# A change to a kernel

A Trainium2 kernel in raw Bass. Each change is traced through the code before it is run; then its result is given, and at the end why.

## The inputs

From the reference program:

~~~python
D_MODEL = 1024
BATCH = 1
SEQ = 512
DEPTH = 2
DEC_BATCH = 8
DEC_SEQ = 1
PAST_LEN = 512
PAGE_SIZE = 128
HEAD_DIM = 64
HEADS_PER_GROUP = 8
DIL_WINDOWS = (128, 512, 2048)
DIL_RATES = (1, 4, 16)
N_DIL = len(DIL_WINDOWS)
ATTN_BLOCK = 128
ATTN_SCALE = HEAD_DIM ** -0.5
ROT_DIM = HEAD_DIM // 4
ROPE_THETA = 500000.0
ATTN_WIDTH = HEADS_PER_GROUP * HEAD_DIM
QKV_COLS = 3 * N_DIL * ATTN_WIDTH
CONV_CH = D_MODEL // 4
CONV_WIDTH = 31
IN_COLS = QKV_COLS + 2 * CONV_CH
MIX_OUT = ATTN_WIDTH + CONV_CH
POOL_WINDOWS = (2, 4, 8, 16)
POOL_GROUPS = len(POOL_WINDOWS)
POOL_CH = D_MODEL // POOL_GROUPS
POOL_PREFIX = max(POOL_WINDOWS) - 1
N_EXPERTS = 16
N_EXPERT_GROUPS = 4
EXPERTS_PER_GROUP = N_EXPERTS // N_EXPERT_GROUPS
TOP_K = 2
D_EXPERT = 256
N_EVEN = (DEPTH + 1) // 2
N_ODD = DEPTH // 2
DN_ALPHA = (2.0 * DEPTH) ** 0.25
DN_BETA = (8.0 * DEPTH) ** -0.25
LN_EPS = 1e-5
kernel_name = 'hybrid_dilated_conv_pool_moe_decoder_step'
~~~

The reference program's inputs, by name, type and shape:

~~~text
x_prompt: float32 [1, 512, 1024]
x_sample: float32 [8, 1, 1024]
cache_attn_w128: float32 [1, 8, 128, 2, 8, 64]
cache_attn_w512: float32 [1, 8, 512, 2, 8, 64]
cache_attn_w2048: float32 [1, 8, 512, 2, 8, 64]
state_conv: float32 [1, 8, 30, 256]
state_pool: float32 [1, 8, 15, 1024]
w_in: float32 [1, 1024, 5120]
b_in: float32 [1, 5120]
conv_w: float32 [1, 31, 256]
conv_b: float32 [1, 256]
conv_ln_g: float32 [1, 256]
conv_ln_b: float32 [1, 256]
w_out: float32 [1, 768, 1024]
pool_w: float32 [1, 4, 256, 256]
pool_b: float32 [1, 4, 256]
pool_scale: float32 [1, 1024]
ln_mix_g: float32 [2, 1024]
ln_mix_b: float32 [2, 1024]
ln_ffn_g: float32 [2, 1024]
ln_ffn_b: float32 [2, 1024]
router_w: float32 [1024, 16]
router_bias: float32 [16]
moe_w1: float32 [2, 16, 1024, 256]
moe_w3: float32 [2, 16, 1024, 256]
moe_w2: float32 [2, 16, 256, 1024]
~~~

## The kernel

This version passes the check below. Parts that the changes do not touch are left out, as marked.

~~~python
import math
from contextlib import ExitStack
import concourse.bass as bass
import numpy as np
from concourse import mybir
F32 = mybir.dt.float32
I32 = mybir.dt.int32
ALU = mybir.AluOpType
ACT = mybir.ActivationFunctionType
AX = mybir.AxisListType.X
P = 128
D, SEQ, NS = 1024, 512, 8
PT = SEQ // P
NT = PT + 1
KT = D // P
NG, NH, HD = 3, 8, 64
AW = NH * HD
NPAIR = NH // 2
QKV = 3 * NG * AW
CC, CW = 256, 31
RATES = (1, 4, 16)
SCALE = HD ** -0.5
NEG = -1e30
NE, DE = 16, 256
TOK = SEQ + NS
ALPHA = 4.0 ** 0.25
# ... lines 27 to 29 left out
def rows_of(t):
    return P if t < PT else NS
# ... lines 32 to 35 left out
def constants():
# ... lines 37 to 56 left out
    sel = np.zeros((P, NPAIR, P), np.float32)
# ... lines 58 to 85 left out
        before = np.where(p - P > j - w, 1.0 / w, 0.0)[:, 0:16]
# ... lines 87 to 96 left out
class Chain:
    def __init__(self, engine, sem):
        self.engine, self.sem, self.n = engine, sem, 0
    def link(self, ins):
        self.n += 1
        ins.then_inc(self.sem, 1)
        self.engine.wait_ge(self.sem, self.n)
class Chip:
    pass
def bank(k, i, n=1):
    return k.ps[:, i * 512:(i + n) * 512]
def cst(k, name, rows=P):
    a, n = WHERE[name]
    return k.cst[0:rows, a:a + n]
def project_and_attend(k, st):
    nc, A = k.nc, k.A
    sb = lambda name, shape, dt=F32: st.enter_context(nc.sbuf_tensor(name, shape, dt))
# ... lines 114 to 118 left out
    bias = sb("b_in_chunk", [P, 2, 512])
# ... lines 120 to 122 left out
    V = k.w2a[:].rearrange("p s c (a n) -> p s (c a) n", a=2)
# ... lines 124 to 126 left out
    S = sb("scores", [P, 2, 512])
# ... lines 128 to 131 left out
    sem = k.sem
# ... lines 133 to 139 left out
    v_out = [sem(f"v_out{g}") for g in range(NG)]
# ... lines 141 to 150 left out
    turn = [u for u, (c, t) in enumerate(units) if c % 3 < 2 and t < PT]
# ... lines 152 to 156 left out
    for g in range(NG):
        for t in range(PT):
            nh = 2 if g == 0 else 4
            for h0 in range(0, NH, 2 * nh):
                for odd in range(2):
# ... lines 162 to 168 stand in the diff
        step_of.append(at)
        at += 1
    batch_at = {s: i for i, s in enumerate(step_of)}
    STEPS = step_of[-1] + 3
# ... lines 173 to 202 left out
    def _(sp):
# ... lines 204 to 220 left out
        for t in range(NT):
            if t >= 2:
                sp.wait_ge(x_turned, t - 1)
            src = A["x_prompt"][0, t * P:(t + 1) * P] if t < PT else A["x_sample"][:, 0]
# ... lines 225 to 227 left out
        kept = []
        for g, cache in enumerate((A["cache0"], A["cache1"], A["cache2"])):
            L = cache.shape[2]
            drop = 1 if g < 2 else 0
            for n in range(NS):
                src = cache[0, n, drop:L].rearrange("s w h e -> s (w h e)")
# ... lines 234 to 240 left out
    def _(pe):
        ident = cst(k, "ident")
        pe.wait_ge(k.cst_in, 64)
        for cc in range(2):
# ... lines 245 to 258 left out
        def project(u):
            c, t = units[u]
            if t == 0:
                n = c + 1
                pe.wait_ge(w_in[n % 2], 32 * (n // 2 + 1) - (16 if n % 2 == 0 else 0))
            if u == 0:
                pe.wait_ge(conv_taken, 4)
            if u >= 2:
                pe.wait_ge(proj_taken, u - 1)
            R = rows_of(t)
            for kk in range(KT):
                last = pe.matmul(bank(k, u % 2)[0:R], tile_cols(kk, c // 3, t), W[:, (c + 1) % 2, kk],
                                 start=kk == 0, stop=kk == KT - 1)
            last.then_inc(proj_done, 1)
        def turn_qk(u):
# ... lines 274 to 277 left out
            src = qk[:, 2 * (units[u][0] % 3) + qk_no[u] % 2]
# ... lines 279 to 346 left out
    def _(act):
# ... lines 348 to 351 left out
        for t in range(NT):
            R = rows_of(t)
            act.wait_ge(x_turned, t + 1)
            for hh in range(2):
                src = bank(k, 2 * (t % 2) + hh).rearrange("p (k c) -> p k c", c=P)[:, :, 0:R]
# ... lines 357 to 369 left out
        def softmax(i):
# ... lines 371 to 375 left out
            for n, h in enumerate(heads):
                cols = slice((n * nb + b0) * P, (n + 1) * nb * P)
                last = act.activation(PR[:, i % 2, cols], S[:, i % 2, cols], ACT.Exp,
                                      bias=k.nm[:, g, t, h:h + 1], scale=SCALE,
# ... lines 380 to 410 left out
    def _(dve):
        ch = Chain(dve, k.dve_chain)
        ch.n = k.dve_n
        def take(u):
            c, t = units[u]
            R = rows_of(t)
            dve.wait_ge(proj_done, u + 1)
            kind, g = c % 3, c // 3
            if t == PT:
                dst = smp[:, kind, g]
            elif kind == 2:
                dst = V[:, g % 2, t]
                if g == 2:
                    dve.wait_ge(pv_done, first[1])
                    dve.wait_ge(v_out[0], v_total[0])
            else:
                i = qk_no[u]
                dst = qk[:, 2 * kind + i % 2]
                if i >= 2:
                    j = turn_no[[x for x in turn if units[x][0] % 3 == kind][i - 2]]
                    dve.wait_ge(qk_turned, j + 1)
                    if kind == 1 and kcount[i - 2]:
                        dve.wait_ge(kout[i % 2], kcount[i - 2])
            dve.tensor_tensor(dst, bank(k, u % 2)[0:R], bias[0:R, c % 2], ALU.add).then_inc(proj_taken, 1)
# ... lines 435 to 451 left out
        def keep_o(i):
# ... lines 453 to 457 left out
            src = bank(k, 6).rearrange("p (j c) -> p j c", c=P)
# ... lines 459 to 465 left out
        def tap(w):
            for cc in range(2):
                src, dst = k.glu[:, cc, w:w + SEQ], k.conv[:, cc, 0:SEQ]
# ... lines 469 to 487 left out
    def _(pool):
        ch = Chain(pool, k.pool_chain)
        ch.n = k.pool_n
# ... lines 491 to 494 left out
        for u in range(NU):
# ... lines 496 to 499 left out
            if kind < 2:
                row = smp[:, kind, g] if t == PT else qk[:, 2 * kind + qk_no[u] % 2]
# ... lines 502 to 515 left out
            if t == PT:
                src = smp[:, kind, g]
                if kind == 0:
                    pool.dma_start(k.q_scr[:, g], src).then_inc(smp_out, 16)
                else:
                    pool.dma_start(k.kv_scr[:, g, kind - 1], src).then_inc(smp_out, 16)
                    L = new_s[g].shape[2]
# ... lines 523 to 526 left out
            elif kind:
                i = g * PT + t
                src = qk[:, 2 + i % 2] if kind == 1 else V[:, g % 2, t]
# ... lines 530 to 538 left out
def merge_and_convolve(k, st):
    nc, A, sem = k.nc, k.A, k.sem
    sb = lambda name, shape, dt=F32: st.enter_context(nc.sbuf_tensor(name, shape, dt))
    NK2 = 32 + NG
    mT = sb("neg_maxT", [NH, NG, SEQ])
    lT = sb("exp_sumsT", [NH, NG, SEQ])
    mm = sb("merge_min", [NH, SEQ])
    ll = sb("merge_sum", [NH, SEQ])
    part = sb("merge_part", [P, 2, NG, SEQ])
    NI = 4
    kv = k.w13a[:, 0].rearrange("p (i g) c -> p i g c", g=2)
    kve = k.w2a[0:NK2, 0].rearrange("p a (b c) -> p (a b) c", b=2)
    qb = sb("q_broadcast", [P, NI, 2, AW])
    qe = sb("q_broadcast_last", [NK2, NI, AW])
    S = sb("sample_scores", [P, NG, NS * NH])
    PRS = sb("sample_probs", [NS * NH, 2 * P + NK2])
    small = sb("sample_small", [NS * NH, 4])
    PT_ = sb("sample_probsT", [P, NG, NS * NH])
    onec = sb("sample_rows", [P, NS, NS])
    orow = sb("sample_out", [NS, AW])
# ... lines 559 to 561 left out
    crow = sb("conv_out_rows", [P, CC])
    grow = sb("glu_out_rows", [30, 2, CC])
    lng = sb("conv_ln", [P, 2, CC])
    stats = sb("conv_stats", [P, 2, 8])
    y = sb("conv_rows_y", [P, 2, CC])
    k_in = [sem(f"k_cached{i}") for i in range(NI)]
    v_in = [sem(f"v_cached{i}") for i in range(NI)]
# ... lines 569 to 575 stand in the diff
    c_turned, c_kept, c_var, c_pow, c_lin, c_act, c_back, c_backk = (sem(n) for n in (
        "conv_turned", "conv_kept", "conv_var", "conv_rstd", "conv_lin", "conv_silu", "conv_back", "conv_back_kept"))
    st_turned, st_kept, g_turned, g_kept, out2, ones_in = (sem(n) for n in (
        "state_turned", "state_kept", "glu_turned", "glu_kept", "stage2_out", "sample_rows_in"))
    caches = (A["cache0"], A["cache1"], A["cache2"])
    def keep_heads(copy, dst, bank0):
        for g in range(NG):
# ... lines 583 to 588 left out
    def _(sp):
        sp.dma_start(lng[:, 0], A["conv_ln_g"][0].partition_broadcast(P)).then_inc(st_in, 16)
        sp.dma_start(lng[:, 1], A["conv_ln_b"][0].partition_broadcast(P)).then_inc(st_in, 16)
        for i in range(2):
            sp.dma_start(strow[:, i], A["state_conv"][0, 4 * i:4 * i + 4].rearrange("n w c -> (n w) c")
                         ).then_inc(st_in, 16)
        for which in range(2):
            for n in range(NS):
                i = n % NI
                done = (k_in, v_in)[which][i]
                if which == 0 and n >= NI:
                    sp.wait_ge(s_ready, 2 * (n - NI + 1))
                if which == 1 and n < NI:
                    sp.wait_ge(s_ready, 2 * (NS - NI + n + 1))
                if which == 1 and n >= NI:
                    sp.wait_ge(vprod, n - NI + 1)
                    sp.wait_ge(vprod_d, 2 * (n - NI + 1))
                for g in range(2):
                    src = caches[g][0, n].rearrange("s w h e -> s w (h e)")[:, which]
                    if g:
                        src = src.rearrange("(i r) c -> r i c", r=RATES[g])[0]
                    sp.dma_start(kv[:, i, g], src).then_inc(done, 16)
                src = caches[2][0, n].rearrange("s w h e -> s w (h e)")[:, which]
                sp.dma_start(kve[0:32, i], src.rearrange("(i r) c -> r i c", r=RATES[2])[0]).then_inc(done, 16)
                sp.dma_start(kve[32:NK2, i], k.kv_scr[n, :, which]).then_inc(done, 16)
                if which == 0:
# ... lines 615 to 621 stand in the diff
                sp.dma_start(k.h[:, 0:PT], A["x_prompt"][0].rearrange("(t p) d -> p t d", p=P)).then_inc(k.x_again_in, 16)
                sp.dma_start(k.h[0:NS, PT], A["x_sample"][:, 0]).then_inc(k.x_again_in, 16)
        sp.dma_start(A["s_conv"][0, :, 0:CW - 2], A["state_conv"][0, :, 1:CW - 1]).then_inc(out2, 16)
        sp.wait_ge(g_kept, 2)
# ... lines 626 to 629 left out
    def _(pe):
        ident = cst(k, "ident")
        for j, src in enumerate((k.nm, k.sums)):
# ... lines 633 to 636 left out
        for cc in range(2):
# ... lines 638 to 640 left out
        pe.wait_ge(st_in, 64)
        for cc in range(2):
            for i in range(2):
                last = pe.transpose(bank(k, 7)[:, cc * 256 + i * 120:cc * 256 + (i + 1) * 120],
                                    strow[:, i, cc * P:(cc + 1) * P], ident[0:120, 0:120])
        last.then_inc(st_turned, 1)
        pe.wait_ge(m_kept, 6)
        pe.wait_ge(g_kept, 2)
        pe.wait_ge(st_kept, 1)
        def conv_row(t):
            R = rows_of(t)
# ... lines 652 to 658 stand in the diff
            R = rows_of(t)
            pe.wait_ge(c_act, t + 1)
# ... lines 661 to 705 stand in the diff
    def _(act):
        act.wait_ge(m_turned, 1)
        keep_heads(act.copy, lT, 3)
        act.wait_ge(g_turned, 1)
        act.copy(grow[:, 0], bank(k, 6)[0:30, 0:CC]).then_inc(g_kept, 1)
        act.copy(grow[0:NS, 1], bank(k, 6)[0:NS, CC:2 * CC]).then_inc(g_kept, 1)
        act.wait_ge(e_neg, 1)
        act.activation(mT[:], mT[:], ACT.Exp).then_inc(e_exp, 1)
        for t in range(NT):
            R = rows_of(t)
            act.wait_ge(c_lin, t + 1)
            if t >= 2:
# ... lines 718 to 727 stand in the diff
        ch = Chain(dve, k.dve_chain)
        ch.n = k.dve_n
        dve.wait_ge(m_turned, 1)
        keep_heads(dve.tensor_copy, mT, 0)
# ... lines 732 to 736 left out
        def sample_conv():
            for cc in range(2):
                last = dve.tensor_tensor(stT[:, cc], stT[:, cc], k.taps[:, cc:cc + 1, 0:CW - 1].to_broadcast([P, NS, CW - 1]),
                                         ALU.mult)
            ch.link(last)
            ch.link(dve.tensor_reduce(ssum[:], stT[:], AX, ALU.add))
            for cc in range(2):
                last = dve.scalar_tensor_tensor(out=ssum[:, cc], in0=k.glu_s[:, cc], scalar=k.taps[:, cc, CW - 1:CW],
                                                in1=ssum[:, cc], op0=ALU.mult, op1=ALU.add)
            ch.link(last)
            for cc in range(2):
                last = dve.tensor_scalar(k.conv[:, cc, SEQ:TOK], ssum[:, cc], k.taps[:, cc, CW:CW + 1], None, ALU.add)
            last.then_inc(st_kept, 1)
        def merge_shift():
            ch.link(dve.tensor_tensor(mm[:], mT[:, 0], mT[:, 1], ALU.min))
            ch.link(dve.tensor_tensor(mm[:], mm[:], mT[:, 2], ALU.min))
            for g in range(NG):
                last = dve.tensor_tensor(mT[:, g], mm[:], mT[:, g], ALU.subtract)
            last.then_inc(e_neg, 1)
        def merge_weights():
            dve.wait_ge(e_exp, 1)
            ch.link(dve.tensor_tensor(lT[:], lT[:], mT[:], ALU.mult))
            ch.link(dve.tensor_tensor(ll[:], lT[:, 0], lT[:, 1], ALU.add))
            ch.link(dve.tensor_tensor(ll[:], ll[:], lT[:, 2], ALU.add))
            ch.link(dve.reciprocal(ll[:], ll[:]))
            for g in range(NG):
                last = dve.tensor_tensor(lT[:, g], mT[:, g], ll[:], ALU.mult)
            last.then_inc(f_ready, 1)
# ... lines 765 to 771 stand in the diff
            dve.wait_ge(c_pow, t + 1)
            if t:
                dve.wait_ge(c_act, t)
            ch.link(dve.tensor_scalar(crow[0:R], row, stats[0:R, t % 2, 6:7], stats[0:R, t % 2, 0:1],
                                      ALU.subtract, ALU.mult))
            dve.engine_nop().then_inc(c_kept, 1)
            ch.link(dve.tensor_tensor(crow[0:R], crow[0:R], lng[0:R, 0], ALU.mult))
            dve.tensor_tensor(crow[0:R], crow[0:R], lng[0:R, 1], ALU.add).then_inc(c_lin, 1)
        def sample_scores(n):
            i = n % NI
            dve.wait_ge(k_in[i], 7 * 16 * (n // NI + 1))
            ch.link(dve.tensor_tensor(qe[:, i], kve[:, i], qe[:, i], ALU.mult))
            dve.wait_ge(prod, n + 1)
            dve.tensor_reduce(S[:, 0:2, n * NH:(n + 1) * NH], qb[:, i].rearrange("p g (h e) -> p g h e", e=HD), AX,
# ... lines 786 to 837 stand in the diff
    def _(pool):
        pool.memset(onec[:], 0.0).then_inc(ones_in, 1)
        pool.wait_ge(ones_in, 1)
        for n in range(NS):
            pool.memset(onec[:, n, n:n + 1], 1.0).then_inc(ones_in, 1)
        def times_q(n):
            i = n % NI
            pool.wait_ge(k_in[i], 7 * 16 * (n // NI + 1))
            pool.tensor_tensor(qb[:, i], kv[:, i], qb[:, i], ALU.mult).then_inc(prod, 1)
        def rstd(t):
# ... lines 848 to 858 stand in the diff
            pool.wait_ge(v_in[i], 4 * 16 * (n // NI + 1))
            pool.wait_ge(s_ready, 2 * NS)
            if n >= NI:
                pool.wait_ge(v_summed, n - NI + 1)
            w = PT_[:, 0, n * NH:(n + 1) * NH].unsqueeze(2).to_broadcast([P, NH, HD])
            pool.tensor_tensor(qb[:, i, 0].rearrange("p (h e) -> p h e", e=HD),
                               kv[:, i, 0].rearrange("p (h e) -> p h e", e=HD), w, ALU.mult).then_inc(vprod, 1)
class RowNorm:
    def __init__(self, k, st, name, g_dram, b_dram):
        self.k, self.name, self.g_dram, self.b_dram = k, name, g_dram, b_dram
        sb = lambda n, shape: st.enter_context(k.nc.sbuf_tensor(f"{name}_{n}", shape, F32))
        self.gb = sb("gain_shift", [P, 2, D])
        self.stats = sb("stats", [P, NT, 16])
        (self.gb_in, self.var, self.rstd, self.shift, self.normed, self.scaled, self.done) = (
            k.sem(f"{name}_{n}") for n in ("gain_in", "var", "rstd", "shift", "normed", "scaled", "done"))
    def load(self, sp):
        sp.dma_start(self.gb[:, 0], self.g_dram.partition_broadcast(P)).then_inc(self.gb_in, 16)
        sp.dma_start(self.gb[:, 1], self.b_dram.partition_broadcast(P)).then_inc(self.gb_in, 16)
    def moments(self, dve, ch, t):
        R, s = rows_of(t), self.stats
        for hh in range(2):
# ... lines 880 to 887 left out
        R, s = rows_of(t), self.stats
# ... lines 889 to 891 left out
        R, s, h = rows_of(t), self.stats, self.k.h
# ... lines 893 to 896 left out
        R, h = rows_of(t), self.k.h
# ... lines 898 to 902 left out
        R, h = rows_of(t), self.k.h
# ... lines 904 to 907 left out
class Router:
    def __init__(self, k, st, l):
        self.k, self.l = k, l
        sb = lambda n, shape, dt=F32: st.enter_context(k.nc.sbuf_tensor(f"route{l}_{n}", shape, dt))
# ... lines 912 to 914 left out
        self.LG = sb("logits", [P, NT, NE])
        self.sc, self.sel, self.tmp = sb("scores", [P, NT, NE]), sb("selection", [P, NT, NE]), sb("tmp", [P, NT, NE])
        self.pairs, self.grp, self.gw = sb("pairs", [P, NT * 4, 6]), sb("groups", [P, NT, 4]), sb("group_pick", [P, NT, 4])
        self.oh, self.A = sb("one_hot", [P, 2, NT, NE]), sb("chosen", [P, NT, NE])
# ... lines 919 to 933 left out
    def turn(self, pe, t, done):
        k, R = self.k, rows_of(t)
        pe.wait_ge(done, t + 1)
        if t:
            pe.wait_ge(self.kept, 2 * t)
        for kk in range(KT):
            last = pe.transpose(bank(k, 4 + kk // 4)[:, (kk % 4) * P:(kk % 4) * P + R],
                                k.h[0:R, t, kk * P:(kk + 1) * P], cst(k, "ident", R)[:, 0:R])
        last.then_inc(self.turned, 1)
    def keep(self, engine_copy, wait, t, half):
        k, R = self.k, rows_of(t)
        wait(self.turned, t + 1)
        src = bank(k, 4 + half).rearrange("p (k c) -> p k c", c=P)[:, :, 0:R]
        engine_copy(self.hT[:, 4 * half:4 * half + 4, t * P:t * P + R], src).then_inc(self.kept, 1)
    def logits(self, pe, t):
        k, R = self.k, rows_of(t)
        pe.wait_ge(self.kept, 2 * (t + 1))
        if t == 0:
            pe.wait_ge(self.w_in, 32)
        for kk in range(KT):
            last = pe.matmul(bank(k, 7)[0:R, t * NE:(t + 1) * NE], self.hT[:, kk, t * P:t * P + R], self.rw[:, kk],
                             start=kk == 0, stop=kk == KT - 1)
        last.then_inc(self.lg, 1)
# ... lines 957 to 1078 left out
        for dst, src in ((k.put[l], self.T), (k.get[l], f[:, 1])):
# ... lines 1080 to 1082 left out
def project_out(k, st):
    nc, A, sem = k.nc, k.A, k.sem
    wo = k.wo
    norm = RowNorm(k, st, "mixnorm0", A["ln_mix_g"][0], A["ln_mix_b"][0])
    route = Router(k, st, 0)
    mixed, taken, stored = (sem(n) for n in ("mixed0", "mixed0_taken", "h0_stored"))
    block = st.enter_context(nc.Block())
    @block.sync
# ... lines 1091 to 1121 stand in the diff
    def _(act):
        for t in range(NT):
            norm.normalise(act, t)
            route.keep(act.copy, act.wait_ge, t, 0)
        route.act(act)
    @block.vector
# ... lines 1128 to 1143 stand in the diff
            if t >= 2:
                route.keep(dve.tensor_copy, dve.wait_ge, t - 2, 1)
        route.dve(dve, ch)
        k.dve_n = ch.n
    @block.gpsimd
    def _(pool):
        for t in range(NT + 1):
            if t < NT:
                norm.power(pool, t)
            if t:
                norm.offset(pool, t - 1)
NW = 4
def load_expert(k, sp, l, slot, e, done):
    A = k.A
    w13, w2 = (k.w13a, k.w2a) if slot < 2 else (k.w13b, k.w2b)
    slot %= 2
# ... lines 1160 to 1167 stand in the diff
    sb = lambda name, shape, dt=F32: st.enter_context(nc.sbuf_tensor(f"moe{l}_{name}", shape, dt))
    XG, XT = sb("rows", [P, NW, D]), sb("rowsT", [P, KT, P])
    HS, G, GT = sb("silu", [P, DE]), sb("gated", [P, DE]), sb("gatedT", [P, 2, P])
    Y = sb("results", [P, NW, D])
    gi, pi = sb("get_column", [P, NW], I32), sb("put_column", [P, NW], I32)
    sem = lambda n: k.sem(f"moe{l}_{n}")
    got, put = [sem(f"got{i}") for i in range(NW)], [sem(f"put{i}") for i in range(NW)]
    (cleared, columns, fetches, stores, x_turned, x_kept, h_done, silu_done, g_ready, g_turned, gT_kept, y_done, y_kept) = (
        sem(n) for n in ("cleared", "columns", "fetches", "stores", "x_turned", "x_kept", "h_done", "silu_done", "g_ready", "g_turned", "gT_kept",
                         "y_done", "y_kept"))
# ... lines 1178 to 1217 left out
    def _(pe):
        ident = cst(k, "ident")
# ... lines 1220 to 1430 left out
class Combine:
    def __init__(self, k, st, l):
# ... lines 1433 to 1435 left out
        self.scaled, self.joined = k.sem(f"join{l}_scaled"), k.sem(f"join{l}_joined")
    def load(self, sp, t):
        R = rows_of(t)
        if t >= 2:
            sp.wait_ge(self.joined, t - 1)
# ... lines 1441 to 1443 left out
    def scale(self, act, t):
        h = self.k.h[0:rows_of(t), t]
        act.mul(h, h, ALPHA).then_inc(self.scaled, 1)
    def join(self, dve, ch, t):
        R, k = rows_of(t), self.k
        dve.wait_ge(self.y_in[t % 2], 32 * (t // 2 + 1))
        dve.wait_ge(self.scaled, t + 1)
        for j in range(2):
# ... lines 1452 to 1454 left out
            if j == 0:
                ch.link(last)
        last.then_inc(self.joined, 1)
        dve.wait_ge(self.joined, t + 1)
def pool_mixer(k, st):
# ... lines 1460 to 1472 stand in the diff
            for t in range(2):
                join.load(sp, t)
            norm.load(sp)
            sp.dma_start(band[:], A["consts"][:, NCONST:].rearrange("p (g c) -> p g c", c=BAND)).then_inc(s_in, 16)
# ... lines 1477 to 1488 stand in the diff
            for t in range(NT):
                R = rows_of(t)
                pe.wait_ge(norm.done, t + 1)
                if t >= 2:
                    pe.wait_ge(kept, 2 * (t - 1))
                for kk in range(KT):
                    cols = slice(kk * P, (kk + 1) * P)
# ... lines 1496 to 1507 left out
                last.then_inc(pooled, 1)
        def keep(copy, wait, t, half):
            R = rows_of(t)
            wait(pooled, t + 1)
            src = bank(k, 2 * (t % 2) + half).rearrange("p (k c) -> p k c", c=P)[:, :, 0:R]
# ... lines 1513 to 1535 left out
        def _(pool):
            for t in range(NT + 1):
                if t < NT:
                    norm.power(pool, t)
                if t:
                    norm.offset(pool, t - 1)
# ... lines 1542 to 1568 stand in the diff
                pe.wait_ge(biased, t - 1)
            for g in range(4):
                for c in range(2):
                    last = pe.matmul(bank(k, 2 * (t % 2) + g // 2)[0:R, (g % 2) * 256:(g % 2 + 1) * 256],
                                     dT[:, 2 * g + c, t * P:t * P + R], pw[:, g, c], start=c == 0, stop=c == 1)
            last.then_inc(mixed, 1)
# ... lines 1575 to 1585 left out
    def _(act):
        for t in range(NT):
            norm1.normalise(act, t)
            route.keep(act.copy, act.wait_ge, t, 0)
        route.act(act)
    @block.vector
# ... lines 1592 to 1598 stand in the diff
                dve.wait_ge(mixed, t + 1)
                if t >= 2:
                    dve.wait_ge(joined, t - 1)
                dve.tensor_tensor(tmp[0:R, t % 2], k.ps[0:R, 1024 * (t % 2):1024 * (t % 2) + D], vec[0:R, 0], ALU.add
                                  ).then_inc(biased, 1)
            if 1 <= t <= NT:
                R = rows_of(t - 1)
                h = k.h[0:R, t - 1]
                dve.wait_ge(scaled, t)
                dve.scalar_tensor_tensor(out=h, in0=h, scalar=ALPHA, in1=tmp[0:R, (t - 1) % 2], op0=ALU.mult, op1=ALU.add
                                         ).then_inc(joined, 1)
                dve.wait_ge(joined, t)
                norm1.moments(dve, ch, t - 1)
            if 2 <= t <= NT + 1:
                norm1.gain(dve, t - 2)
            if t >= 3:
                route.keep(dve.tensor_copy, dve.wait_ge, t - 3, 1)
        route.dve(dve, ch)
# ... lines 1617 to 1623 stand in the diff
                pool.wait_ge(biased, t + 1)
                pool.tensor_tensor(tmp[0:R, t % 2], tmp[0:R, t % 2], vec[0:R, 1], ALU.mult).then_inc(scaled, 1)
            if 1 <= t <= NT:
                norm1.power(pool, t - 1)
            if t >= 2:
                norm1.offset(pool, t - 2)
def finish(k, st):
    nc, A = k.nc, k.A
    join = Combine(k, st, 1)
    norm = RowNorm(k, st, "ffnnorm1", A["ln_ffn_g"][1], A["ln_ffn_b"][1])
    stored = k.sem("y_stored")
    block = st.enter_context(nc.Block())
    @block.sync
    def _(sp):
# ... lines 1638 to 1641 left out
        for t in range(NT):
            sp.wait_ge(norm.done, t + 1)
            dst = A["y_prompt"][0, t * P:(t + 1) * P] if t < PT else A["y_sample"][:, 0]
            sp.dma_start(dst, k.h[0:rows_of(t), t]).then_inc(stored, 16)
        sp.wait_ge(stored, 16 * NT)
# ... lines 1647 to 1654 left out
        ch = Chain(dve, k.dve_chain)
        ch.n = k.dve_n
# ... lines 1657 to 1669 left out
def program(nc, A, stages=9):
    with ExitStack() as top:
        k = Chip()
        k.nc, k.A, k.top = nc, A, top
# ... lines 1674 to 1682 left out
        k.sem = lambda name: top.enter_context(nc.semaphore(name))
        sb = lambda name, shape, dt=F32: top.enter_context(nc.sbuf_tensor(name, shape, dt))
        k.ps = top.enter_context(nc.psum_tensor("banks", [P, 8 * 512], F32))
        k.cst = sb("constants", [P, NCONST])
# ... lines 1687 to 1690 left out
        k.n_ahead = (2, NW)
# ... lines 1692 to 1694 left out
        k.w_moe = [[k.sem(f"experts{l}_in{i}") for i in range(NW)] for l in range(2)]
# ... lines 1696 to 1700 left out
        k.wo_in, k.x_again_in = k.sem("w_out_in"), k.sem("x_again_in")
        k.dve_chain, k.pool_chain, k.act_chain = k.sem("dve_chain"), k.sem("pool_chain"), k.sem("act_chain")
        k.dve_n = k.pool_n = k.act_n = 0
        k.sem = stage_sem
        with ExitStack() as mid:
            msb = lambda name, shape, dt=F32: mid.enter_context(nc.sbuf_tensor(name, shape, dt))
            k.oT = msb("oT", [P, NG, NPAIR, SEQ])
# ... lines 1708 to 1716 left out
            k.mixT = msb("mixT", [P, 6, TOK])
# ... lines 1718 to 1745 left out
def kernel(**inputs):
# ... lines 1747 to 1750 left out
    arrays, A = {}, {}
    for name in _INS:
        a = _np.ascontiguousarray(inputs[name])
        arrays[f"in_{name}"] = a
        A[_SHORT.get(name, name)] = nc.dram_tensor(f"in_{name}", a.shape, F32, kind="ExternalInput").ap()
    arrays["in_consts"] = CONST
    A["consts"] = nc.dram_tensor("in_consts", CONST.shape, F32, kind="ExternalInput").ap()
    for name, shape in _OUTS:
        A[name] = nc.dram_tensor(f"out_{name}", shape, F32, kind="ExternalOutput").ap()
# ... lines 1760 to 1762 left out
~~~

## The check

Each version is built for the chip and then run in the instruction-level simulator with its race detector on. The run must end, and the outputs must be finite and agree with the reference within bounds. A version can fail by a data race, a semaphore race, a deadlock, NaN or inf, wrong values, a read of memory that it has not written, or a refusal by the build. The simulator fills memory that was never written with NaN and refuses most reads of bytes that still belong to an earlier tile. The race detector takes semaphore waits and drains, with what follows from them, as order. Queue order serves between TensorE's matmuls and transposes, except in the row-tile case below; on another engine it does not order a compute instruction's write after an earlier compute instruction's read, whatever the distance. It also counts as data races, when nothing orders them, two engines on one PSUM bank and 32-partition quadrant, reads included; two matmuls from different row tiles of one tiling mode into one bank and quadrant; and two Pool instructions in which different Q7 cores both read or both write the same 16 partitions, the cores being counted from each operand's start partition. A wait on an engine's compute instruction covers its earlier compute instructions. Most reads of SBUF or PSUM bytes last written under another tensor's name are refused, padding included.

## Change 1, to the kernel above

~~~diff
--- before.py
+++ after.py
@@ -162,7 +162,7 @@
                     batches.append((g, t, list(range(h0 + odd, h0 + 2 * nh, 2)), 2 if g == 0 else 1))
     first = {g: next(i for i, b in enumerate(batches) if b[0] == g) for g in range(NG)}
     U0 = 4
-    ready_step = lambda g: U0 + 15 * (g + 1) + 2
+    ready_step = lambda g: U0 + 3 * NT * g + 2 * NT + 2
     step_of, at = [], 0
     for b in batches:
         at = max(at, ready_step(b[0]))
@@ -569,7 +569,8 @@
     st_in = sem("state_in")
     prod, s_ready, s_turned, sp_ready, sp_turned, spT = (sem(n) for n in (
         "k_times_q", "s_scored", "s_scores_turned", "s_probs_ready", "s_probs_turned", "s_probsT_ready"))
-    vprod_d = sem("p_times_v_last")
+    merged, mixed, taken = sem("pairs_merged"), sem("prompt_mixed"), sem("prompt_mixed_taken")
+    vprod_g, vprod_d = sem("p_times_v_group1"), sem("p_times_v_joined")
     vprod, v_summed, o_row, o_rowT, o_rowT_kept = (sem(n) for n in ("p_times_v", "v_summed", "o_row", "o_row_turned", "o_row_kept"))
     e_neg, e_exp = sem("merge_shift"), sem("merge_exp")
     m_turned, m_kept, f_ready, f_spread, f_used = (sem(n) for n in ("max_turned", "max_kept", "weights_ready", "weights_spread", "weights_used"))
@@ -615,7 +616,8 @@
                     sp.dma_start(qb[:, i], k.q_scr[n, 0:2].partition_broadcast(P)).then_inc(done, 16)
                     sp.dma_start(qe[0:32, i], k.q_scr[n, 2].partition_broadcast(32)).then_inc(done, 16)
                     sp.dma_start(qe[32:NK2, i], k.q_scr[n]).then_inc(done, 16)
-            if which == 0:
+                if (which, n) != (0, NI - 1):
+                    continue
                 src = A["w_out"][0].rearrange("(k p) n -> p k n", p=P)
                 sp.dma_start(k.wo[0], src[:, 0:4]).then_inc(k.wo_in, 16)
                 sp.dma_start(k.wo[1], src[:, 4:6]).then_inc(k.wo_in, 16)
@@ -652,7 +654,7 @@
             if t >= 2:
                 pe.wait_ge(c_kept, t - 1)
             for cc in range(2):
-                last = pe.transpose(bank(k, t % 2)[0:R, cc * P:(cc + 1) * P],
+                last = pe.transpose(bank(k, 3 + t % 2)[0:R, cc * P:(cc + 1) * P],
                                     k.conv[:, cc, t * P:t * P + R], ident)
             last.then_inc(c_turned, 1)
         def conv_back(t):
@@ -661,45 +663,59 @@
             if t >= 2:
                 pe.wait_ge(c_backk, t - 1)
             for cc in range(2):
-                last = pe.transpose(bank(k, 2 + t % 2)[:, cc * P:cc * P + R], y[0:R, t % 2, cc * P:(cc + 1) * P],
+                last = pe.transpose(bank(k, 5 + t % 2)[:, cc * P:cc * P + R], y[0:R, t % 2, cc * P:(cc + 1) * P],
                                     ident[0:R, 0:R])
             last.then_inc(c_back, 1)
+        def spread(j):
+            for g in range(NG):
+                if j:
+                    pe.wait_ge(f_used, NG * (j - 1) + g + 1)
+                pe.matmul(bank(k, g), cst(k, "sel", NH)[:, j * P:(j + 1) * P], lT[:, g], start=True, stop=True
+                          ).then_inc(f_spread, 1)
+        def project(t):
+            if t == 0:
+                pe.wait_ge(k.wo_in, 32)
+                pe.wait_ge(merged, NPAIR)
+                pe.wait_ge(c_backk, NT)
+            if t >= 2:
+                pe.wait_ge(taken, 2 * (t - 1))
+            for hh in range(2):
+                for kk in range(6):
+                    last = pe.matmul(bank(k, 3 + 2 * (t % 2) + hh), k.mixT[:, kk, t * P:(t + 1) * P],
+                                     k.wo[kk // 4][:, kk % 4, 512 * hh:512 * hh + 512], start=kk == 0, stop=kk == 5)
+                last.then_inc(mixed, 1)
+        pe.wait_ge(f_ready, 1)
         for t in range(NT + 1):
+            if t < NPAIR:
+                spread(t)
             if t < NT:
                 conv_row(t)
             if t:
                 conv_back(t - 1)
+        project(0)
+        project(1)
         pe.wait_ge(s_ready, 2 * NS)
         for g in range(NG):
             n = P if g < 2 else NK2
-            last = pe.transpose(bank(k, 4)[0:NS * NH, g * P:g * P + n], S[0:n, g], ident[0:n, 0:n])
+            last = pe.transpose(bank(k, 7)[0:NS * NH, g * P:g * P + n], S[0:n, g], ident[0:n, 0:n])
         last.then_inc(s_turned, 1)
-        pe.wait_ge(f_ready, 1)
-        for j in range(NPAIR):
-            if j == 1:
-                pe.wait_ge(c_backk, NT)
-            for g in range(NG):
-                b = (5, 6, 7, 0, 1, 2)[3 * (j % 2) + g]
-                if j >= 2:
-                    pe.wait_ge(f_used, NG * (j - 2) + g + 1)
-                pe.matmul(bank(k, b), cst(k, "sel", NH)[:, j * P:(j + 1) * P], lT[:, g], start=True, stop=True
-                          ).then_inc(f_spread, 1)
+        project(2)
         pe.wait_ge(sp_ready, 1)
         for g in range(NG):
             n = P if g < 2 else NK2
-            last = pe.transpose(bank(k, 3)[0:n, g * 64:(g + 1) * 64], PRS[:, g * P:g * P + n], ident[0:64, 0:64])
+            last = pe.transpose(bank(k, 0)[0:n, g * 64:(g + 1) * 64], PRS[:, g * P:g * P + n], ident[0:64, 0:64])
         last.then_inc(sp_turned, 1)
         pe.wait_ge(ones_in, 1 + NS)
         for n in range(NS):
-            pe.wait_ge(vprod, n + 1)
+            if n == 0:
+                project(3)
             pe.wait_ge(vprod_d, 2 * (n + 1))
             i = n % NI
-            for g in range(2):
-                pe.matmul(bank(k, 4)[0:NS], onec[:, n], qb[:, i, g], start=n == 0 and g == 0, stop=False)
-            pe.matmul(bank(k, 4)[0:NS], onec[0:NK2, n], qe[:, i], start=False, stop=n == NS - 1).then_inc(v_summed, 1)
+            pe.matmul(bank(k, 1)[0:NS], onec[:, n], qb[:, i, 1], start=n == 0, stop=False)
+            pe.matmul(bank(k, 1)[0:NS], onec[0:NK2, n], qe[:, i], start=False, stop=n == NS - 1).then_inc(v_summed, 1)
         pe.wait_ge(o_row, 1)
         for j in range(NPAIR):
-            last = pe.transpose(bank(k, 3)[:, 192 + j * NS:192 + (j + 1) * NS], orow[:, j * P:(j + 1) * P],
+            last = pe.transpose(bank(k, 0)[:, 192 + j * NS:192 + (j + 1) * NS], orow[:, j * P:(j + 1) * P],
                                 ident[0:NS, 0:NS])
         last.then_inc(o_rowT, 1)
     @block.scalar
@@ -718,10 +734,10 @@
                 act.wait_ge(c_back, t - 1)
             act.activation(y[0:R, t % 2], crow[0:R], ACT.Silu).then_inc(c_act, 1)
             act.wait_ge(c_back, t + 1)
-            src = bank(k, 2 + t % 2)[:, 0:CC].rearrange("p (c n) -> p c n", c=2)[:, :, 0:R]
+            src = bank(k, 5 + t % 2)[:, 0:CC].rearrange("p (c n) -> p c n", c=2)[:, :, 0:R]
             act.copy(k.mixT[:, 4:6, t * P:t * P + R], src).then_inc(c_backk, 1)
         act.wait_ge(e_neg, 2)
-        act.activation(PRS[:], bank(k, 4)[0:64, 0:2 * P + NK2], ACT.Exp, bias=small[:, 1:2], scale=SCALE,
+        act.activation(PRS[:], bank(k, 7)[0:64, 0:2 * P + NK2], ACT.Exp, bias=small[:, 1:2], scale=SCALE,
                        accum_out=small[:, 2:3]).then_inc(e_exp, 1)
     @block.vector
     def _(dve):
@@ -765,7 +781,7 @@
         def conv_norm(t):
             R = rows_of(t)
             dve.wait_ge(c_turned, t + 1)
-            row = bank(k, t % 2)[0:R, 0:CC]
+            row = bank(k, 3 + t % 2)[0:R, 0:CC]
             ch.link(dve.bn_stats(stats[0:R, t % 2, 0:6], row))
             ch.link(dve.bn_aggr(stats[0:R, t % 2, 6:8], stats[0:R, t % 2, 0:6]))
             dve.tensor_scalar(stats[0:R, t % 2, 7:8], stats[0:R, t % 2, 7:8], EPS, None, ALU.add).then_inc(c_var, 1)
@@ -786,52 +802,66 @@
                               ALU.add).then_inc(s_ready, 1)
             dve.tensor_reduce(S[0:NK2, 2, n * NH:(n + 1) * NH], qe[:, i].rearrange("p (h e) -> p h e", e=HD), AX,
                               ALU.add).then_inc(s_ready, 1)
-        for n in range(NS):
-            sample_scores(n)
-            if n == 0:
-                sample_conv()
-            if n == 1:
-                merge_shift()
-            if n == 2:
-                merge_weights()
-                dve.wait_ge(st_in, 64)
-            if n >= NS - NT:
-                conv_norm(n - (NS - NT))
-        dve.wait_ge(s_turned, 1)
-        ch.link(dve.tensor_reduce(small[:, 0:1], bank(k, 4)[0:64, 0:2 * P + NK2], AX, ALU.max))
-        dve.tensor_scalar(small[:, 1:2], small[:, 0:1], -SCALE, None, ALU.mult).then_inc(e_neg, 1)
-        for j in range(NPAIR):
+        def merge(j):
             for g in range(NG):
                 dve.wait_ge(f_spread, NG * j + g + 1)
-                b = (5, 6, 7, 0, 1, 2)[3 * (j % 2) + g]
-                last = dve.tensor_tensor(part[:, j % 2, g], bank(k, b), k.oT[:, g, j], ALU.mult)
+                last = dve.tensor_tensor(part[:, j % 2, g], bank(k, g), k.oT[:, g, j], ALU.mult)
                 last.then_inc(f_used, 1)
             dve.wait_ge(f_used, NG * (j + 1))
             ch.link(dve.tensor_tensor(part[:, j % 2, 0], part[:, j % 2, 0], part[:, j % 2, 1], ALU.add))
-            ch.link(dve.tensor_tensor(k.mixT[:, j, 0:SEQ], part[:, j % 2, 0], part[:, j % 2, 2], ALU.add))
-            if j == 0:
-                dve.wait_ge(e_exp, 2)
-                ch.link(dve.reciprocal(small[:, 3:4], small[:, 2:3]))
-                dve.tensor_scalar(PRS[:], PRS[:], small[:, 3:4], None, ALU.mult).then_inc(sp_ready, 1)
+            dve.tensor_tensor(k.mixT[:, j, 0:SEQ], part[:, j % 2, 0], part[:, j % 2, 2], ALU.add).then_inc(merged, 1)
+        def take(t):
+            for hh in range(2):
+                dve.wait_ge(mixed, 2 * t + hh + 1)
+                z = k.h[:, t, 512 * hh:512 * hh + 512]
+                dve.scalar_tensor_tensor(out=z, in0=z, scalar=ALPHA, in1=bank(k, 3 + 2 * (t % 2) + hh),
+                                         op0=ALU.mult, op1=ALU.add).then_inc(taken, 1)
+        sample_conv()
+        merge_shift()
+        sample_scores(0)
+        merge_weights()
+        dve.wait_ge(st_in, 64)
+        for t in range(NT):
+            if t < NPAIR:
+                merge(t)
+            conv_norm(t)
+        dve.wait_ge(k.x_again_in, 32)
+        for n in range(1, NS):
+            if n == NS // 2:
+                take(0)
+            sample_scores(n)
+        take(1)
+        dve.wait_ge(s_turned, 1)
+        ch.link(dve.tensor_reduce(small[:, 0:1], bank(k, 7)[0:64, 0:2 * P + NK2], AX, ALU.max))
+        dve.tensor_scalar(small[:, 1:2], small[:, 0:1], -SCALE, None, ALU.mult).then_inc(e_neg, 1)
+        dve.wait_ge(e_exp, 2)
+        ch.link(dve.reciprocal(small[:, 3:4], small[:, 2:3]))
+        dve.tensor_scalar(PRS[:], PRS[:], small[:, 3:4], None, ALU.mult).then_inc(sp_ready, 1)
         dve.wait_ge(sp_turned, 1)
-        dve.tensor_copy(PT_[:, 0:2], bank(k, 3)[:, 0:128].rearrange("p (g m) -> p g m", g=2)).then_inc(spT, 1)
-        dve.tensor_copy(PT_[0:NK2, 2], bank(k, 3)[0:NK2, 128:192]).then_inc(spT, 1)
+        dve.tensor_copy(PT_[:, 0:2], bank(k, 0)[:, 0:128].rearrange("p (g m) -> p g m", g=2)).then_inc(spT, 1)
+        dve.tensor_copy(PT_[0:NK2, 2], bank(k, 0)[0:NK2, 128:192]).then_inc(spT, 1)
         dve.wait_ge(spT, 2)
         for n in range(NS):
+            if n == NI:
+                take(2)
             i = n % NI
             dve.wait_ge(v_in[i], 4 * 16 * (n // NI + 1))
             if n >= NI:
                 dve.wait_ge(v_summed, n - NI + 1)
             w = PT_[:, 1, n * NH:(n + 1) * NH].unsqueeze(2).to_broadcast([P, NH, HD])
             dve.tensor_tensor(qb[:, i, 1].rearrange("p (h e) -> p h e", e=HD),
-                              kv[:, i, 1].rearrange("p (h e) -> p h e", e=HD), w, ALU.mult).then_inc(vprod_d, 1)
+                              kv[:, i, 1].rearrange("p (h e) -> p h e", e=HD), w, ALU.mult).then_inc(vprod_g, 1)
             w = PT_[0:NK2, 2, n * NH:(n + 1) * NH].unsqueeze(2).to_broadcast([NK2, NH, HD])
             dve.tensor_tensor(qe[:, i].rearrange("p (h e) -> p h e", e=HD),
                               kve[:, i].rearrange("p (h e) -> p h e", e=HD), w, ALU.mult).then_inc(vprod_d, 1)
+            dve.wait_ge(vprod_g, n + 1)
+            dve.wait_ge(vprod, n + 1)
+            dve.tensor_tensor(qb[:, i, 1], qb[:, i, 1], qb[:, i, 0], ALU.add).then_inc(vprod_d, 1)
+        take(3)
         dve.wait_ge(v_summed, NS)
-        dve.tensor_copy(orow[:], bank(k, 4)[0:NS]).then_inc(o_row, 1)
+        dve.tensor_copy(orow[:], bank(k, 1)[0:NS]).then_inc(o_row, 1)
         dve.wait_ge(o_rowT, 1)
-        dve.tensor_copy(k.mixT[:, 0:4, SEQ:TOK], bank(k, 3)[:, 192:192 + NPAIR * NS].rearrange("p (j n) -> p j n", n=NS)
+        dve.tensor_copy(k.mixT[:, 0:4, SEQ:TOK], bank(k, 0)[:, 192:192 + NPAIR * NS].rearrange("p (j n) -> p j n", n=NS)
                         ).then_inc(o_rowT_kept, 1)
         k.dve_n = ch.n
     @block.gpsimd
@@ -848,11 +878,11 @@
             R = rows_of(t)
             pool.wait_ge(c_var, t + 1)
             pool.tensor_tensor(stats[0:R, t % 2, 0:1], stats[0:R, t % 2, 7:8], cst(k, "mhalf", R), ALU.pow).then_inc(c_pow, 1)
-        for n in range(NS + 1):
-            if n < NS:
-                times_q(n)
-            if n > NS - NT:
-                rstd(n - (NS - NT) - 1)
+        times_q(0)
+        for n in range(1, NS):
+            times_q(n)
+            if n <= NT:
+                rstd(n - 1)
         pool.wait_ge(spT, 2)
         for n in range(NS):
             i = n % NI
@@ -1091,31 +1121,25 @@
     def _(sp):
         norm.load(sp)
         route.load(sp)
-        load_expert(k, sp, 0, 0, 0, k.w_moe[0][0])
+        first_experts(k, sp, 0, 0, 1)
         for t in range(NT):
             if t == NT - 1:
-                sp.wait_ge(mixed, 2 * NT)
-                load_expert(k, sp, 0, 1, 1, k.w_moe[0][1])
+                sp.wait_ge(mixed, 2)
+                first_experts(k, sp, 0, 1, 2)
             sp.wait_ge(norm.done, t + 1)
             sp.dma_start(k.h_scr[0][t * P:t * P + rows_of(t)], k.h[0:rows_of(t), t]).then_inc(stored, 16)
         sp.wait_ge(stored, 16 * NT)
     @block.tensor
     def _(pe):
-        pe.wait_ge(k.wo_in, 32)
-        for t in range(NT + 2):
-            if t < NT:
-                R = rows_of(t)
-                if t >= 2:
-                    pe.wait_ge(taken, 2 * (t - 1))
-                for hh in range(2):
-                    for kk in range(6):
-                        last = pe.matmul(bank(k, 2 * (t % 2) + hh)[0:R], k.mixT[:, kk, t * P:t * P + R],
-                                         wo[kk // 4][:, kk % 4, 512 * hh:512 * hh + 512], start=kk == 0, stop=kk == 5)
-                    last.then_inc(mixed, 1)
-            if t >= 2:
-                route.turn(pe, t - 2, norm.done)
-            if t >= 3:
-                route.logits(pe, t - 3)
+        for hh in range(2):
+            for kk in range(6):
+                last = pe.matmul(bank(k, hh)[0:NS], k.mixT[:, kk, SEQ:TOK], wo[kk // 4][:, kk % 4, 512 * hh:512 * hh + 512],
+                                 start=kk == 0, stop=kk == 5)
+            last.then_inc(mixed, 1)
+        for t in range(NT):
+            route.turn(pe, t, norm.done)
+            if t:
+                route.logits(pe, t - 1)
         route.logits(pe, NT - 1)
         route.pe_tables(pe)
     @block.scalar
@@ -1128,16 +1152,15 @@
     def _(dve):
         ch = Chain(dve, k.dve_chain)
         ch.n = k.dve_n
-        dve.wait_ge(k.x_again_in, 32)
         for t in range(NT + 2):
+            if t == PT:
+                for hh in range(2):
+                    dve.wait_ge(mixed, hh + 1)
+                    z = k.h[0:NS, t, 512 * hh:512 * hh + 512]
+                    dve.scalar_tensor_tensor(out=z, in0=z, scalar=ALPHA, in1=bank(k, hh)[0:NS],
+                                             op0=ALU.mult, op1=ALU.add).then_inc(taken, 1)
+                dve.wait_ge(taken, 2)
             if t < NT:
-                R = rows_of(t)
-                for hh in range(2):
-                    dve.wait_ge(mixed, 2 * t + hh + 1)
-                    z = k.h[0:R, t, 512 * hh:512 * hh + 512]
-                    dve.scalar_tensor_tensor(out=z, in0=z, scalar=ALPHA, in1=bank(k, 2 * (t % 2) + hh)[0:R],
-                                             op0=ALU.mult, op1=ALU.add).then_inc(taken, 1)
-                dve.wait_ge(taken, 2 * t + 2)
                 norm.moments(dve, ch, t)
             if 1 <= t <= NT:
                 norm.gain(dve, t - 1)
@@ -1160,8 +1183,8 @@
     sp.dma_start(w13[:, slot, :, 0:DE], A["moe_w1"][l, e].rearrange("(k p) f -> p k f", p=P)).then_inc(done, 16)
     sp.dma_start(w13[:, slot, :, DE:2 * DE], A["moe_w3"][l, e].rearrange("(k p) f -> p k f", p=P)).then_inc(done, 16)
     sp.dma_start(w2[:, slot], A["moe_w2"][l, e].rearrange("(k p) n -> p k n", p=P)).then_inc(done, 16)
-def first_experts(k, sp, l):
-    for e in range(k.n_ahead[l]):
+def first_experts(k, sp, l, e0, e1):
+    for e in range(e0, e1):
         load_expert(k, sp, l, e, e, k.w_moe[l][e])
 def experts(k, st, l):
     nc, A = k.nc, k.A
@@ -1460,13 +1483,16 @@
     nc, A, sem = k.nc, k.A, k.sem
     sb = lambda name, shape, dt=F32: st.enter_context(nc.sbuf_tensor(name, shape, dt))
     dT = sb("pooledT", [P, KT, TOK])
+    pw = sb("pool_w", [P, 4, 2, 256])
+    vec = sb("pool_bias_scale", [P, 2, D])
     with ExitStack() as early:
         esb = lambda name, shape: early.enter_context(nc.sbuf_tensor(name, shape, F32))
         join = Combine(k, early, 0)
         norm = RowNorm(k, early, "ffnnorm0", A["ln_ffn_g"][0], A["ln_ffn_b"][0])
         srow = esb("pool_state_rows", [15 * NS, D])
         band = esb("pool_bands", [P, len(WINDOWS), BAND])
-        pooled, kept, s_in, ended = (sem(n) for n in ("pooled", "pooled_kept", "pool_state_in", "pool_out"))
+        pooled, kept, s_in, v_in, ended = (sem(n) for n in ("pooled", "pooled_kept", "pool_state_in", "pool_w_in",
+                                                            "pool_out"))
         block = early.enter_context(nc.Block())
         @block.sync
         def _(sp):
@@ -1477,12 +1503,16 @@
             sp.dma_start(srow[:], A["state_pool"][0].rearrange("n w d -> (n w) d")).then_inc(s_in, 16)
             for t in range(2, NT):
                 join.load(sp, t)
-            first_experts(k, sp, 1)
+            sp.dma_start(pw[:], A["pool_w"][0].rearrange("g (c p) n -> p g c n", p=P)).then_inc(v_in, 16)
+            sp.dma_start(vec[:, 0], A["pool_b"][0].rearrange("g n -> (g n)").partition_broadcast(P)).then_inc(v_in, 16)
+            sp.dma_start(vec[:, 1], A["pool_scale"][0].partition_broadcast(P)).then_inc(v_in, 16)
             sp.dma_start(A["s_pool"][0, :, 0:14], A["state_pool"][0, :, 1:15]).then_inc(ended, 16)
+            first_experts(k, sp, 1, 0, 2)
             sp.wait_ge(norm.done, NT)
             sp.dma_start(A["p_pool"][0, 0], k.h[P - 15:P, PT - 1]).then_inc(ended, 16)
             sp.dma_start(A["s_pool"][0, :, 14], k.h[0:NS, PT]).then_inc(ended, 16)
             sp.wait_ge(ended, 48)
+            sp.wait_ge(v_in, 48)
         @block.tensor
         def _(pe):
             pe.wait_ge(s_in, 32)
@@ -1542,27 +1572,21 @@
     k.end_stage()
     norm1 = RowNorm(k, st, "mixnorm1", A["ln_mix_g"][1], A["ln_mix_b"][1])
     route = Router(k, st, 1)
-    pw = sb("pool_w", [P, 4, 2, 256])
-    vec = sb("pool_bias_scale", [P, 2, D])
     tmp = sb("pool_rows", [P, 2, D])
-    pw_in = sem("pool_w_loaded")
-    v_in, mixed, biased, scaled, joined, stored = (sem(n) for n in (
-        "pool_bias_scale_in", "mixed1", "pool_biased", "pool_scaled", "mixed1_joined", "h1_stored"))
+    mixed, biased, scaled, joined, stored = (sem(n) for n in (
+        "mixed1", "pool_biased", "pool_scaled", "mixed1_joined", "h1_stored"))
     block = st.enter_context(nc.Block())
     @block.sync
     def _(sp):
-        sp.dma_start(pw[:], A["pool_w"][0].rearrange("g (c p) n -> p g c n", p=P)).then_inc(pw_in, 16)
-        sp.dma_start(vec[:, 0], A["pool_b"][0].rearrange("g n -> (g n)").partition_broadcast(P)).then_inc(v_in, 16)
-        sp.dma_start(vec[:, 1], A["pool_scale"][0].partition_broadcast(P)).then_inc(v_in, 16)
         norm1.load(sp)
         route.load(sp)
+        first_experts(k, sp, 1, 2, NW)
         for t in range(NT):
             sp.wait_ge(norm1.done, t + 1)
             sp.dma_start(k.h_scr[1][t * P:t * P + rows_of(t)], k.h[0:rows_of(t), t]).then_inc(stored, 16)
         sp.wait_ge(stored, 16 * NT)
     @block.tensor
     def _(pe):
-        pe.wait_ge(pw_in, 16)
         def mix(t):
             R = rows_of(t)
             if t >= 2:
@@ -1592,7 +1616,6 @@
     def _(dve):
         ch = Chain(dve, k.dve_chain)
         ch.n = k.dve_n
-        dve.wait_ge(v_in, 32)
         for t in range(NT + 3):
             if t < NT:
                 R = rows_of(t)
@@ -1617,7 +1640,6 @@
         k.dve_n = ch.n
     @block.gpsimd
     def _(pool):
-        pool.wait_ge(v_in, 32)
         for t in range(NT + 2):
             if t < NT:
                 R = rows_of(t)
~~~

### Trace

1. Hunks in order.
- `ready_step`: `U0+15(g+1)+2` becomes `U0+15g+12`.
- New semaphores `merged`, `mixed`, `taken`, `vprod_g`.
- SP: the `wo` and `k.h` loads move from after K load n=7 to after K load n=3.
- PE: `conv_row` goes to banks 3/4, `conv_back` to 5/6, `spread` to 0..2, new `project` to 3..6. Score transposes use bank 7, probability transposes bank 0, V sum bank 1.
- ACT: follows banks 5/6 and 7.
- DVE: new `merge`, `take`, new order, new add `qb[:,i,1] += qb[:,i,0]`.
- Pool: `rstd(n-1)` now follows `times_q(n)`.
- `project_out`: only the sample tile is projected; several waits are removed.
- `first_experts` takes a range.
- `pool_mixer`: `pw` and `vec` are loaded in the early block; experts 2 and 3 load in the later block.

2. `ready_step`. Old values are 21, 36, 51; new values are 16, 31, 46. Units run c-major with NT=5, so for g=0 q is u=0..4, k is 5..9, V is 10..14. The first batch moves from step 21 to 16. With U0=4, V tile t sits at step 14+t, if the step of unit u is U0+u. Scores need only q and k. The P·V stage trails by some steps (`STEPS = step_of[-1] + 3`) and needs V tiles up to t. The loops and waits that decide this are left out (lines 173–202, 279–346, 435–451), so no finding is drawn here.

3. Deadlock among SP, Pool and DVE? DVE now runs `sample_scores(0)`, all five `conv_norm`, and then scores 1..7. `conv_norm(t)` waits `c_pow >= t+1`. Pool's order is q0, q1, r0, q2, r1, q3, r2, q4, r3, q5, r4.
- `rstd(3)` sits behind `times_q(4)`, which waits `k_in[0] >= 224`. SP issues load n=4 after `s_ready >= 2`, given by `sample_scores(0)`. That is met before any `conv_norm`.
- `rstd(4)` sits behind `times_q(5)`: i=1, `pool.wait_ge(k_in[1], 7*16*2)` = 224.
- SP issues load n=5 only after `sp.wait_ge(s_ready, 2 * (n - NI + 1))` = 2·2 = 4.
- `s_ready` rises by 2 per `sample_scores`, so 4 needs `sample_scores(1)`.

4. Where is `sample_scores(1)` on DVE? The new order is `for t in range(NT): merge(t); conv_norm(t)`, then `wait_ge(k.x_again_in, 32)`, then `for n in range(1, NS): sample_scores(n)`. So it is behind `conv_norm(4)`, which holds `dve.wait_ge(c_pow, t + 1)` = 5.
- `c_pow` is raised once per `rstd`; the value 5 needs `rstd(4)`.
- The Pool loop is checked by hand: `if n <= NT: rstd(n - 1)` gives n=1..5, so `rstd(4)` comes at n=5, after `times_q(5)`.
- The first round of loads for n=1 gives `k_in[1]` seven increments: kv twice, kve twice, qb, qe twice, 7·16 = 112. The V loads use `v_in`. Nothing else raises `k_in[1]`, so 224 needs load n=5.
- Cycle: DVE `conv_norm(4)` waits `c_pow >= 5`; Pool `rstd(4)` is behind `k_in[1] >= 224`; SP load 5 waits `s_ready >= 4`; `s_ready` stays at 2 until DVE passes `conv_norm(4)`.
- Both increments of `s_ready` are in `sample_scores`; PE, SP and Pool only wait on it. The cycle closes on every schedule.
- In the old order `conv_norm(4)` followed `sample_scores(7)` and `rstd(4)` came at n=8, so the cycle did not exist.

5. Is anything met before the hang? Banks at the start of the stage: PE waits `m_kept >= 6`, `g_kept >= 2`, `st_kept >= 1` before the loop. These cover the reads of banks 0..5 by `keep_heads`, bank 6 by ACT and bank 7 by DVE, so `spread(0)` and `conv_row(0)` write free banks. `st_kept` comes from DVE; its wait on `st_turned` is in lines 732–736, left out.

6. `spread` and `merge`. `spread(j)` for g waits `f_used >= 3(j-1)+g+1`: j=1 gives 1, 2, 3, and j=3 gives 7, 8, 9, each the read of the same bank in the previous pair. `merge(j)` waits `f_spread >= 3j+g+1`. `part[:, j%2]` is rewritten in `merge(2)` after `merge(0)`'s last add read it. The chain links of `conv_norm(0)` wait on later DVE instructions, which covers that add. PE order spread(t), conv_row(t), conv_back(t-1) against DVE order merge(t), conv_norm(t) has no cycle: `conv_back(t-1)` needs `c_act >= t`, from `conv_norm(t-1)`. `pe.wait_ge(f_ready, 1)` needs `merge_weights`, behind `sample_scores(0)`, which needs only `times_q(0)`.

7. Conv banks. `conv_row(t)` into bank 3+t%2 waits `c_kept >= t-1`, raised by the nop after a chain link on the last read of that bank. `conv_back(t)` into 5+t%2 waits `c_backk >= t-1`. DVE reads 0..4, ACT reads 5/6, so no two readers share a bank. `stats[.., t%2, 0:1]` is written by Pool after `c_var` and read after `c_pow`, both kept.

8. `lT` and `mT`: `spread` reads `lT` after `f_ready`. `mixT[:, j, 0:SEQ]` is written by DVE and `mixT[:, 4:6]` by ACT, disjoint ranges.

9. Early `wo` and `k.h` loads. They are now issued after load n=3 with no wait, rather than after `s_ready >= 8`. The definition of `k.wo` is left out. The comparison `project_out` makes (expert slot 1 loaded only after `mixed`) points to slot 1 of the expert buffers, while `kv` and `kve` view slot 0; the alias cannot be confirmed from printed lines. `take` reads `k.h` after `x_again_in >= 32`.

10. Past the hang, briefly. `project(0)` waits `wo_in`, `merged >= 4`, `c_backk >= 5`, which cover banks 3..6. `project(2)` waits `taken >= 2`, `project(3)` waits `taken >= 4`; both takes precede `s_turned` or score 4 on DVE. `take(2)` at n=4 needs `mixed >= 6`, already issued. `vprod_d >= 2(n+1)` is now raised by the `qe` product and the add, which waits `vprod_g` and `vprod`. Pool rewrites `qb[:, i, 0]` after `v_summed >= n-3`, which follows the add through PE's wait. Bank 1's last reader `merge(3)` is covered by `merged`. In `pool_mixer`, `sp.wait_ge(v_in, 48)` closes the three loads before the stage ends; the space total cannot be formed. In `project_out`, `mixed >= 2` guards the slot 1 load.

11. Weighing. The cycle of steps 3–4 rests on printed lines only and holds on every schedule: DVE at `c_pow >= 5`, Pool at `k_in[1] >= 224`, SP at `s_ready >= 4`. Ahead of it could come only a refusal for space or semaphores at build, or a fault from the earlier `ready_step`, neither shown by printed lines. The forecast is a deadlock in `merge_and_convolve` at `conv_norm(4)`.

Verdict before the run: it deadlocks (chance of passing: 3 in 100).

### Result

The version deadlocked.

~~~text
DeadlockException: Deadlock detected!
simulate(): machine quiescent with 9 timeline(s) still parked — deadlock:
  Core 0: SP waits for DVE, DVE waits for PL, PL waits for SP.
  The program has branches, so an instruction said to be still to come may never run.
  Core 0: SP is stuck at I-2481 (DMACopy, kernel.py:611): s_scored (Sem125) is 2 and must be >= 4. DVE I-2931 (TensorReduce, kernel.py:801) would add 1, but comes 8 instructions after I-2919, where DVE is stuck; 13 more instructions would add to it.
  Core 0: DVE is stuck at I-2919 (EventSemaphore, just before kernel.py:791): conv_rstd (Sem150) is 4 and must be >= 5. PL I-3086 (TensorTensor, kernel.py:880) would add 1, but comes 1 instruction after I-3084, where PL is stuck.
  Core 0: PL is stuck at I-3084 (TensorTensor, kernel.py:876): k_cached1 (Sem116) is 112 and must be >= 224. SP I-2481 (DMACopy, kernel.py:611) would add 16, but SP is stuck at it; 6 more instructions would add to it.
  Core 0: ACT is stuck at I-2765 (EventSemaphore, just before kernel.py:735): conv_lin (Sem151) is 4 and must be >= 5. DVE I-2925 (TensorTensor, kernel.py:795) would add 1, but comes 4 instructions after I-2919, where DVE is stuck.
  Core 0: PE is stuck at I-2641 (EventSemaphore, just before kernel.py:666): conv_silu (Sem152) is 4 and must be >= 5. ACT I-2766 (Activation, kernel.py:735) would add 1
~~~

## Trying a fix

Steps 3 and 4 found this cycle: SP holds load 5 on `s_scored` 2 of 4, DVE's `conv_norm(4)` holds on `conv_rstd` 4 of 5, and Pool's `times_q(5)` holds on `k_cached1` 112 of 224. The repair must issue `rstd(4)` ahead of `times_q(5)`.

~~~diff
--- before.py
+++ after.py
@@ -881,7 +881,7 @@
         times_q(0)
         for n in range(1, NS):
-            times_q(n)
             if n <= NT:
                 rstd(n - 1)
+            times_q(n)
         pool.wait_ge(spT, 2)
         for n in range(NS):
~~~

Pool now issues `rstd(4)` after `times_q(4)`, whose load needs only `s_ready >= 2` from `sample_scores(0)`. All five `conv_norm` calls can then finish and scores 1 to 7 release the later loads. `rstd(0)` before `times_q(1)` adds no cycle, since the convolution path needs only `times_q(0)`. No count or space changes. The remaining risk is a fault hidden behind the hang, in the early loads, the later stages or the unseen effect of `ready_step`. Chance of passing: 84 in 100.

The patched version passed the check.

The run confirms that the new order ends and passes the check; the patched version was not run on a chip. The patch cures the fault: `rstd(4)` no longer stands behind `times_q(5)`, and no wait was removed. It gives up some freedom on Pool: `times_q(n)` for n = 1 to 5 can no longer run before `rstd(n - 1)`. The early loads and the new `ready_step` passed only as parts of the whole version. The word "must" in the try is too strong: `sample_scores(1)` placed before `conv_norm(4)` on DVE would also break this cycle (not run).

## Why change 1 failed

The rule comes from the code: each engine's waits stand in its program order, so a cycle of waits never clears. The same waits stood in the earlier kernel, where `conv_norm(4)` followed `sample_scores(7)`, so load 5 had long been released. A chip would hang too (not run): the Trainium skill, "Debugging Trainium Hangs", names unsatisfiable semaphore waits as a cause of hangs.

The trace in hindsight. Steps 3 and 4 decided it and hold. Steps 2 and 9, the `st_turned` wait of step 5 and the space total of step 10 rested on left-out lines; the reading of `k.wo` as expert slot 1 was an inference. The "only" of step 11 left out the early loads of step 9, which SP issues before load 5 and so ahead of the hang. The patched version differs from the failing one only in the Pool order, so it carries the new `ready_step`, the early `wo` and `k.h` loads and the early `pw` and `vec`: these pass the build and the simulator, which settles nothing about the chip.

To carry over. When work is reordered on one engine in raw Bass, take each wait that it now reaches earlier and follow its producer back through the waits queued ahead of it on the other engines, including the refill waits of reused buffer slots. Check the last trips, where a second-round load needs a consumer that now comes later.
